# A change to a kernel

A Trainium2 kernel in raw Bass. Each change is traced through the code before it is run; then its result is given, and at the end why.

## The inputs

From the reference program:

~~~python
D_MODEL = 1024
BATCH = 1
SEQ = 1024
DEPTH = 1
DEC_BATCH = 1
DEC_SEQ = 32
PAST_LEN = 256
CHUNK = 64
HEAD_DIM = 64
N_HEADS_FOX = D_MODEL // (2 * HEAD_DIM)
N_HEADS_SWA = D_MODEL // (2 * HEAD_DIM)
N_KV_SWA = 2
GQA_GROUP = N_HEADS_SWA // N_KV_SWA
WINDOW = 128
WIN_CHUNKS = WINDOW // CHUNK
BAND = (WIN_CHUNKS + 1) * CHUNK
Q_BLOCK = 128
NUM_BUCKETS = 32
MAX_DISTANCE = 128
D_FOX = N_HEADS_FOX * HEAD_DIM
D_SWA_Q = N_HEADS_SWA * HEAD_DIM
D_SWA_KV = N_KV_SWA * HEAD_DIM
D_MIX = D_FOX + D_SWA_Q
N_IN = 3 * D_FOX + N_HEADS_FOX + D_SWA_Q + 2 * D_SWA_KV
SPLIT_POINTS = (D_FOX, 2 * D_FOX, 3 * D_FOX, 3 * D_FOX + N_HEADS_FOX,
                3 * D_FOX + N_HEADS_FOX + D_SWA_Q,
                3 * D_FOX + N_HEADS_FOX + D_SWA_Q + D_SWA_KV)
D_FF = -(-8 * D_MODEL // (3 * 256)) * 256
ATTN_SCALE = HEAD_DIM ** -0.5
RMS_EPS = 1e-6
FORGET_BIAS_MEAN = 2.0
NEG_INF = -1e30
kernel_name = "hymba_fox_swa_streaming_step"
_drawn_inputs = setup_inputs
def setup_inputs(seed: int = 0) -> dict:
    key = jax.random.key(seed)
    ks = jax.random.split(key, 20)
    nrm = lambda k, shape, scale: jax.random.normal(k, shape, jnp.float32) * scale
    swa_len = min(WINDOW, PAST_LEN)
    return {
        "x_prompt": nrm(ks[0], (BATCH, SEQ, D_MODEL), 1.0),
        "x_sample": nrm(ks[1], (DEC_BATCH, DEC_SEQ, D_MODEL), 1.0),
        "cache_fox_k": nrm(ks[2], (DEPTH, DEC_BATCH, PAST_LEN, N_HEADS_FOX, HEAD_DIM), 1.0),
        "cache_fox_v": nrm(ks[3], (DEPTH, DEC_BATCH, PAST_LEN, N_HEADS_FOX, HEAD_DIM), 1.0),
        "cache_fox_logf": jax.nn.log_sigmoid(FORGET_BIAS_MEAN + nrm(ks[4], (DEPTH, DEC_BATCH, PAST_LEN, N_HEADS_FOX), 1.0)),
        "cache_swa_k": nrm(ks[5], (DEPTH, DEC_BATCH, swa_len, N_KV_SWA, HEAD_DIM), 1.0),
        "cache_swa_v": nrm(ks[6], (DEPTH, DEC_BATCH, swa_len, N_KV_SWA, HEAD_DIM), 1.0),
        "rel_bias": nrm(ks[7], (NUM_BUCKETS, N_HEADS_SWA), 0.5),
        "g_attn": 1.0 + nrm(ks[8], (DEPTH, D_MODEL), 0.02),
        "w_in": nrm(ks[9], (DEPTH, D_MODEL, N_IN), D_MODEL ** -0.5),
        "b_forget": FORGET_BIAS_MEAN + nrm(ks[10], (DEPTH, N_HEADS_FOX), 0.1),
        "sinks": nrm(ks[11], (DEPTH, N_HEADS_SWA), 0.5),
        "g_out_a": 1.0 + nrm(ks[12], (DEPTH, D_FOX), 0.02),
        "g_out_b": 1.0 + nrm(ks[13], (DEPTH, D_SWA_Q), 0.02),
        "w_out": nrm(ks[14], (DEPTH, D_MIX, D_MODEL), D_MIX ** -0.5),
        "g_ffn": 1.0 + nrm(ks[15], (DEPTH, D_MODEL), 0.02),
        "w_gate": nrm(ks[16], (DEPTH, D_MODEL, D_FF), D_MODEL ** -0.5),
        "w_up": nrm(ks[17], (DEPTH, D_MODEL, D_FF), D_MODEL ** -0.5),
        "w_down": nrm(ks[18], (DEPTH, D_FF, D_MODEL), D_FF ** -0.5),
        "g_final": 1.0 + nrm(ks[19], (D_MODEL,), 0.02),
    }
def setup_inputs(seed=0):
    import zlib
    import numpy as np
    out = dict(_drawn_inputs(seed))
    spreads = {}
    factors = {'sinks': 8.0, 'g_out_a': 5.353, 'g_out_b': 5.293, 'g_ffn': 5.109, 'g_final': 2.833}
    for name, (base, spread) in spreads.items():
        noise = np.random.default_rng([zlib.crc32(name.encode()), seed]).standard_normal(out[name].shape)
        drawn = base * np.exp(spread * noise) if base else spread * noise
        out[name] = __import__('jax').numpy.asarray(drawn.astype(out[name].dtype))
    for name, factor in factors.items():
        out[name] = (out[name] * factor).astype(out[name].dtype)
    return out
~~~

## The kernel

This version passes the check below. Parts that the changes do not touch are left out, as marked.

~~~python
import numpy as np
from contextlib import ExitStack
import concourse.bass as bass
from concourse import mybir
F32 = mybir.dt.float32
F32R = mybir.dt.float32r
BF16 = mybir.dt.bfloat16
ALU = mybir.AluOpType
ACT = mybir.ActivationFunctionType
P = 128
D = 1024
KB = D // P
SEQ = 1024
DEC = 32
TOK = SEQ + DEC
TILES = 9
# ... lines 17 to 34 left out
def rows_of(t):
    return P if t < TILES - 1 else DEC
W_SK, W_SV, W_SQ = 0, 1, 2
def w_fox(i, x):
    return 6 + 3 * i + x
NW = 6 + 3 * PAIRS
SPLIT_F = 0
SPLIT_OUT = 1 + NW
SPLIT_FFN = SPLIT_OUT + KB
WU = [(half, t) for half in range(2) for t in range(TILES)]
NWU = len(WU)
# ... lines 46 to 52 left out
FCH = ((0, 512), (512, 512), (SEQ, DEC))
# ... lines 54 to 63 left out
FU = make_fox()
NFU = len(FU)
# ... lines 66 to 71 left out
LEAD = 9
# ... lines 73 to 82 left out
FILL_X = {v: 5 for v in range(-LEAD, 0)}
FILL_X.update(enumerate((3, 2, 3, 2, 3, 3, 3, 3, 3, 2, 3, 2, 3, 2, 2)))
for _i in range(1, PAIRS - 1):
    FILL_X.update((NFU * _i + _j, _n) for _j, _n in enumerate((5, 5, 5, 6, 6, 5, 4, 4, 4, 4, 4, 5, 5, 5, 5)))
INPUT_STEPS = {4: 3, 5: 4, 6: 1, 7: 2, 8: 3}
FORGET_STEPS = {3: (0, 0, 6), 4: (0, 6, 8), 6: (1, 0, 4), 7: (1, 4, 8)}
FILL_O = {v: 4 + (v >= NX - 7) for v in range(NX - 13, NX)}
FILL_O.update({NX: 6, NX + 1: 7})
OUT_K = (4, 5, 6, 7, 0, 1, 2, 3)
# ... lines 92 to 100 stand in the diff
    def add(place, kind, *args):
        at.setdefault(place, []).append((kind, args))
    def task(place, kind, *args):
        n = len(tasks)
        tasks.append((kind, args))
        if place[0] == "x" and place[1] < 0:
# ... lines 107 to 109 left out
        held.append((("task", n), (b,)))
        add(place, "task", n)
    def minima(place, kind, *args):
        held.append(((kind, *args), (0, 1)))
        add(place, kind, *args)
    def project(place, steps):
# ... lines 116 to 160 left out
    def turned(place):
        i, kind, t0, count = pending[0]
# ... lines 163 to 183 left out
    for v in range(-LEAD, NX + 2):
# ... lines 185 to 208 left out
        if j == 5 and 0 <= v < NX:
            task(("x", v, 3), "amx", i, 2)
        for i_, at_, part_, a_ in VALUES_AT:
            if at_ == v and part_ == 3:
                task(("x", v, part_), "fv", i_, *a_)
        if v > NX - NFU:
            rows_turned(("x", v, 3), min(v - (NX - NFU), TILES + 1))
        if j == 3 and 0 <= v < NX:
            task(("x", v, 4), "amx", i, 1)
# ... lines 218 to 220 left out
PLAN, TASKS, HELD = make_schedule()
NT = len(TASKS)
T_OF = {(_kind, *_a): _n for _n, (_kind, _a) in enumerate(TASKS)}
BANK_OF, BEFORE = {}, {}
for _k, (_item, _banks) in enumerate(HELD):
# ... lines 226 to 233 stand in the diff
    return sum(kind in BY_DVE for kind, _ in TASKS[:n + 1])
def rows_out(n):
    return sum(kind == "fv" for kind, _ in TASKS[:n + 1])
def bank_free(item):
    waits = []
    for p in BEFORE[item]:
        if p is None:
            continue
        if p[0] == "mw":
            waits.append(("w_ttr", 4 * (p[1] + 1)))
        elif p[0] == "mx":
            waits.append(("x_ttr", 2 * (NSEG * p[1] + p[2] + 1)))
        else:
            kind = TASKS[p[1]][0]
            if kind == "fv":
                waits.append(("fv_out", rows_out(p[1])))
                continue
            if kind in BY_ACT:
                waits.append(("ev_act", act_done(p[1])))
            if kind in BY_DVE:
                waits.append(("ev_dve", dve_done(p[1])))
    return sorted(set(waits))
ALL_ACT, ALL_DVE, ALL_LO = act_done(NT - 1), dve_done(NT - 1), lo_done(3 * NW - 1)
STORES = [n for n, (kind, a) in enumerate(TASKS) if kind in ("sk", "fk", "fv") or (kind == "sv" and a[0] >= 4)]
def plan(*place):
    return PLAN.get(place, [])
# ... lines 260 to 272 left out
def build(nc, x_p, x_s, ck_fox, cv_fox, cl_fox, ck_swa, cv_swa, rel_bias, g_attn, w_in, b_forget, sinks,
# ... lines 274 to 288 left out
    with ExitStack() as ctx:
# ... lines 290 to 298 left out
        (ident, tri, mask_l0, mask_l1, mask_r0, mask_r1, small, lft, negc, minus, clog), at = lay(
            1184,
            ("ident", [P, P], F32), ("tri", [P, P], BF16),
            ("mask_l0", [P, P], BF16), ("mask_l1", [P, P], BF16), ("mask_r0", [P, P], BF16), ("mask_r1", [P, P], BF16),
            ("small", [P, 224], F32), ("lft", [P, TILES, NH], F32), ("negc", [P, 11, NH], F32),
            ("minus", [P, P], F32R), ("clog", [P, 2, NH], F32))
# ... lines 305 to 307 left out
        raw2d = [r[:].rearrange("p k m -> p (k m)") for r in raw]
# ... lines 309 to 317 left out
        (bias, bias_t), spw_at = lay(end, ("bias", [P, NH, 2 * P], F32), ("bias_t", [P, 2, 2, 4, P], F32))
# ... lines 319 to 328 left out
        (vw_hi, vw_lo), end = lay(outs_at + 4 * D, ("vw_hi", [P, 11, 3, HD], F32R), ("vw_lo", [P, 11, 3, HD], F32R))
# ... lines 330 to 333 left out
        (wo_hi, wo_lo), _ = lay(reg1, ("wo_hi", [P, KB, D], F32R), ("wo_lo", [P, KB, D], F32R))
# ... lines 335 to 341 left out
        (kvt, outb0, outb1, cache_k, cache_v), end = lay(
            end, ("kvt", [P, TOK], F32), ("outb0", [P, 4, P], F32), ("outb1", [P, 4, P], F32),
            ("cache_k", [P, 2, P], F32), ("cache_v", [P, 2, P], F32))
        outb = (outb0, outb1)
# ... lines 346 to 403 left out
        gw_col = small[:, 206:206 + KB]
        ssb_col, rtb_col, rib_col = ss_col[:, 9:18], rt_col[:, 9:18], ri_col[:, 9:18]
        ps = ctx.enter_context(nc.psum_tensor("ps", [P, 8, 512], F32))
        def bank(b, n=512):
            return ps[:, b, 0:n]
# ... lines 409 to 415 stand in the diff
            x_s x_e x_pl x_m x_ttr x_tm x_pv x_ot x_den x_og ones
            o_in0 o_in1 o_in2 o_in3 o_in4 o_in5 o_in6 o_in7 o_in8
            ob_in0 ob_in1 b_sq b_ms b_rt b_ri xb_in0 xb_in1 x1_out0 x1_out1 op_mm op_ev
            c_xin0 c_xin1 c_sq1 c_ms1 c_rt1 c_ri1 c_t1 c_hi1 c_lo1 c_op c_h2 c_sq2 c_ms2 c_rt2 c_ri2
            c_xn2 c_t2 c_t3 c_hi3 c_lo3
            waited g_mm g_sg g_mul g_hi g_lo d_mm d_y e_t e_sq e_ms e_rt e_ri e_y st_y0 st_y1""".split()
        S = {n: ctx.enter_context(nc.semaphore(n)) for n in names}
# ... lines 423 to 450 left out
        def _(pe):
# ... lines 452 to 466 left out
            def fill(x, k0, k1):
                w, c = divmod(x, 3)
                if k0 == 0:
                    pe.wait_ge(S["cw_lo"], w + 2)
                    if x >= 2:
                        pe.wait_ge(S["pr_act"], x - 1)
                        pe.wait_ge(S["pr_dve"], lo_done(x - 2))
# ... lines 474 to 476 left out
            def task(n):
# ... lines 478 to 492 left out
                elif kind in ("fk", "fv"):
                    i, t0, count = a
# ... lines 495 to 506 left out
                elif kind == "negc":
                    pe.wait_ge(S["f_c"], 3)
                    for blk in range(11):
                        k0, rows = (blk * P, rows_of(blk)) if blk < TILES else (TOK + (blk - 9) * P, P)
# ... lines 511 to 529 left out
                elif kind == "tb":
                    t = a[0] % TILES
                    m = rows_of(t)
                    if a[0] < TILES:
                        src, landed, count = rows_b(t)
# ... lines 535 to 584 left out
            def window_values(u):
# ... lines 586 to 594 left out
                for kv in range(2):
                    out = ps[:, 6 + kv, 0:2 * m]
                    for w in range(WB0[u], WB0[u + 1]):
                        _, rows, vb, _ = window(w)[3]
# ... lines 599 to 602 left out
            def fox_minima(i, g):
                t, k0, nk, mask, _ = SEGS[g]
                m = rows_of(t)
                pe.wait_ge(S["pr_act"], 3 * w_fox(i, 1) + chunk_of(t) + 1)
                if t == 8:
                    pe.wait_ge(S["ev_act"], act_done(T_OF["fc", i]))
# ... lines 609 to 625 left out
            def fox_scores(v):
                i, j = v // NFU, v % NFU
                c, _, k0, rows, q0, n, masked, first, _ = FU[j]
                q = slice(q0, q0 + n)
                b = 2
                if v == 0:
                    pe.wait_ge(S["w_add"], 2 * WB0[NWU])
                else:
                    pe.wait_ge(S["x_e"], 2 * v)
                if first:
                    pe.wait_ge(S["pr_act"], 3 * w_fox(i, 1) + 3)
                    pe.wait_ge(S["pr_dve"], lo_done(3 * w_fox(i, 1) + 2))
                if c == 2 and first:
                    pe.wait_ge(S["ev_act"], act_done(T_OF["fc", i]))
                    pe.wait_ge(S["ev_dve"], dve_done(T_OF["fc", i]))
# ... lines 641 to 645 left out
                if masked:
                    for x in range(2 if rows == P else 1):
                        for h in range(2):
                            hs = slice(h * HD, (h + 1) * HD)
                            pe.matmul(ps[0:rows, b + h, 0:rows], mask_l[x][hs, 0:rows], mask_r[x][hs, 0:rows],
                                      start=False, stop=False)
                if first:
                    pe.wait_ge(S["ev_act"], act_done(T_OF["amx", i, c]))
                for h in range(2):
                    hs = slice(h * HD, (h + 1) * HD)
                    pe.matmul(ps[0:rows, b + h, 0:n], minus[hs, 0:rows], am_x[i % 2][hs, q],
                              start=False, stop=True).then_inc(S["x_s"], 1)
            def fox_values(v):
                i, j = v // NFU, v % NFU
                c, vb, _, rows, q0, n, _, first, last = FU[j]
                at = q0 - FCH[c][0]
# ... lines 662 to 674 stand in the diff
                    vh, vl = (x[0:rows, vb, h:h + 2, :].rearrange("p s d -> p (s d)") for x in (vw_hi, vw_lo))
                    xh, xl = (x[2 * (v % 2) + h][0:rows, 0:n] for x in (ph_x, pl_x))
                    product(ps[:, 6 + h, at:at + n], vh, vl, xh, xl, first, last).then_inc(S["x_pv"], 1)
            def out_steps(t, half, k0, k1):
                m = rows_of(t)
                if k0 == 0:
                    pe.wait_ge(S["ev_dve"], dve_done(T_OF["tb", t]))
                    if t == 0:
                        pe.wait_ge(S["cw_lo"], SPLIT_OUT + 4)
                        pe.wait_ge(S["pr_act"], 3 * NW)
                        pe.wait_ge(S["pr_dve"], ALL_LO)
# ... lines 686 to 695 left out
            def forget(c, k0=0, k1=KB):
                if k0 == 0:
                    pe.wait_ge(S["a_lo"], 2 * tiles_of(c))
                    if c == 0:
                        pe.wait_ge(S["cw_lo"], SPLIT_F + 1)
# ... lines 701 to 704 left out
            def items(*place):
                for kind, a in plan(*place):
                    if kind == "fill":
                        fill(*a)
                    elif kind == "task":
                        task(*a)
                    elif kind == "op":
                        out_steps(*a)
                    elif kind == "mw":
                        window_minima(*a)
                    else:
                        fox_minima(*a)
# ... lines 717 to 870 left out
            def last_down(q, par):
                pe.wait_ge(S["g_lo"], 6 * q + 6)
                pe.wait_ge(S["cw_lo"], at_ffn(q, 5))
# ... lines 874 to 887 left out
        def _(act):
            def split_hi(slot_in, landed, src, dst, free=()):
# ... lines 890 to 892 left out
                act.activation(dst, src, ACT.Copy).then_inc(S["cw_hi"], 1)
# ... lines 894 to 896 left out
            def out_weights_hi(k):
                act.wait_ge(S[f"raw_in{k % 3}"], 16 * raw_in_out(k))
                if k == 0:
                    act.wait_ge(S["pr_pe"], 3 * NW)
                    act.wait_ge(S["gw_in"], 32)
                act.activation(wo_hi[:, k, :], raw2d[k % 3], ACT.Copy, scale=gw_col[:, OUT_K[k]:OUT_K[k] + 1])\
                   .then_inc(S["cw_hi"], 1)
            def columns_hi(t, banks, done_t, t_count, hi, tok, done, free=()):
                m = rows_of(t)
                for j in range(2):
# ... lines 907 to 909 left out
                            act.wait_ge(S[name], value)
                    act.activation(hi[:, 4 * j:4 * j + 4, tok:tok + m],
                                   bank(banks[j], 4 * m).rearrange("p (k m) -> p k m", k=4), ACT.Copy).then_inc(S[done], 1)
            def store_free(n):
                o = STORES.index(n)
# ... lines 915 to 921 stand in the diff
                c0, cn = CHUNKS[c]
                cols, b = slice(c0, c0 + cn), x % 2
                act.wait_ge(S["pr_pe"], x + 1)
                if w == W_SK:
                    if c == 2:
                        act.activation(kvt[:, cols], bank(b, cn), ACT.Copy)
                    act.activation(ks_hi[:, cols], bank(b, cn), ACT.Copy).then_inc(S["pr_act"], 1)
                elif w == W_SV:
                    act.wait_ge(S["g_pe"], T_OF["sk", 8] + 1)
                    act.activation(kvt[:, cols], bank(b, cn), ACT.Copy).then_inc(S["pr_act"], 1)
                elif w < 6:
                    act.activation(qw_hi[(w - W_SQ) // 2][:, (w - W_SQ) % 2, cols], bank(b, cn), ACT.Copy,
                                   scale=-SCALE).then_inc(S["pr_act"], 1)
                else:
                    i, part = (w - 6) // 3, (w - 6) % 3
                    if c == 0 and part == 0:
                        if i < 2:
                            act.wait_ge(S["w_s"], 2 * WB0[TILES * (i + 1)])
                        else:
                            act.wait_ge(S["x_s"], 2 * NFU * (i - 1))
                        act.wait_ge(S["g_pe"], (T_OF["fv", i - 1, 8, 1] if i else T_OF["sv", 8, 1]) + 1)
                    if c == 0 and part == 2:
                        act.wait_ge(S["g_pe"], T_OF["fk", i, 8, 1] + 1)
                    if part == 0:
                        act.activation(k_hi[i % 2][:, cols], bank(b, cn), ACT.Copy)
                        act.activation(kvt[:, cols], bank(b, cn), ACT.Copy).then_inc(S["pr_act"], 1)
                    elif part == 1:
                        act.activation(q_hi[i % 2][:, cols], bank(b, cn), ACT.Copy, scale=-SCALE).then_inc(S["pr_act"], 1)
                    else:
                        act.activation(kvt[:, cols], bank(b, cn), ACT.Copy).then_inc(S["pr_act"], 1)
            def task(n):
                kind, a = TASKS[n]
                b = 4 + BANK_OF["task", n]
                if kind not in BY_ACT:
                    return
                act.wait_ge(S["g_pe"], n + 1)
                if kind == "sk":
                    m = rows_of(a[0])
                    act.activation(store_free(n)[0:m, 0, :], ps[0:m, b, 0:P], ACT.Copy).then_inc(S["ev_act"], 1)
                elif kind == "ck":
                    act.activation(ks_hi[:, TOK:TOK + WIN], bank(b, P), ACT.Copy)
                    act.activation(vs_hi[:, 9, 0:3:2, :], win_v[:].rearrange("p (h d) -> p h d", h=2), ACT.Copy)\
                       .then_inc(S["ev_act"], 1)
                elif kind == "sv":
                    t0, count = a
                    m = rows_of(t0)
                    if t0 >= 4:
                        x = count - 1
                        act.activation(store_free(n)[0:m, 0, :], ps[0:m, b, x * P:(x + 1) * P], ACT.Copy)
                    act.activation(vs_hi[0:m, t0:t0 + count, 0:3:2, :],
                                   ps[0:m, b, 0:count * P].rearrange("p (n h d) -> p n h d", n=count, h=2), ACT.Copy)\
                       .then_inc(S["ev_act"], 1)
                elif kind == "bias":
                    tbl, kv = a
                    act.activation(bias_t[:, tbl, kv, :, :].rearrange("p i q -> p (i q)"), bank(b), ACT.Copy)\
                       .then_inc(S["ev_act"], 1)
                elif kind == "amw":
# ... lines 979 to 981 left out
                    act.activation(am_w[u % 3][:, 0:2 * m], bank(b, 2 * m), ACT.Copy).then_inc(S["ev_act"], 1)
                elif kind == "amx":
                    i, c = a
                    q0, count = FCH[c]
                    act.activation(am_x[i % 2][:, q0:q0 + count], bank(b, count), ACT.Copy).then_inc(S["ev_act"], 1)
                elif kind == "fc":
                    act.activation(k_hi[a[0] % 2][:, TOK:CW_WIDTH], bank(b, PAST), ACT.Copy).then_inc(S["ev_act"], 1)
                elif kind == "tb":
                    m = rows_of(a[0] % TILES)
                    if a[0] == 0:
                        act.wait_ge(S["pr_pe"], 3 * NW)
                    elif a[0] >= 2:
                        act.wait_ge(S["op_mm"], 2 * (a[0] - 1))
                    act.activation(m_hi[a[0] % 2][:, :, 0:m], bank(b, 4 * m).rearrange("p (k m) -> p k m", k=4), ACT.Copy)\
                       .then_inc(S["ev_act"], 1)
                else:
                    i, t0, count = a
                    m = rows_of(t0)
                    rows = ps[0:m, b, 0:count * P]
                    kept = store_free(n)[0:m, 0:count, :]
                    out = act.activation(kept, rows.rearrange("p (n d) -> p n d", n=count), ACT.Copy)
                    if kind == "fk":
# ... lines 1004 to 1020 stand in the diff
                        task(*a)
                    elif kind == "fill" and a[2] == KB:
                        chunk_out(a[0])
                        if weight_after(a[0], a[2]):
                            weight_hi(weight_after(a[0], a[2]))
            def window_exp(w):
                u, _, t, (_, rows, _, _) = window(w)
                n = 2 * rows_of(t)
                if w >= 4:
                    act.wait_ge(S["w_pv"], 2 * window_done(w - 4))
                for kv in range(2):
                    s = sp_w[2 * (w % 2) + kv][0:rows, 0:n]
                    act.wait_ge(S["w_add"], 2 * w + kv + 1)
                    act.activation(ph_w[2 * (w % 4) + kv][0:rows, 0:n], s, ACT.Exp, scale=-1.0)
                    act.activation(s, s, ACT.Exp, scale=-1.0).then_inc(S["w_e"], 1)
            def window_sinks(u):
                m = rows_of(WU[u][1])
                act.wait_ge(S["w_tm"], 3 * u + 1)
                if u >= 4:
                    act.wait_ge(S["ev_dve"], dve_done(T_OF["otw", u - 4]))
                act.activation(es_col[u % 4][0:m], dw_col[u % 2][0:m], ACT.Exp, scale=-1.0).then_inc(S["w_es"], 1)
            def window_out(u):
                m = rows_of(WU[u][1])
                if u >= 1:
                    act.wait_ge(S["g_pe"], T_OF["otw", u - 1] + 1)
                for kv in range(2):
                    act.wait_ge(S["w_pv"], 2 * u + kv + 1)
                    act.activation(ot_w[kv][:, 0:2 * m], ps[:, 6 + kv, 0:2 * m], ACT.Copy).then_inc(S["w_ot"], 1)
            def fox_exp(v):
                i, j = v // NFU, v % NFU
                _, vb, _, rows, _, n, _, _, _ = FU[j]
                if v >= 2:
                    act.wait_ge(S["x_pv"], 2 * (v - 1))
# ... lines 1054 to 1063 left out
            def fox_out(v):
# ... lines 1065 to 1069 left out
                else:
                    act.wait_ge(S["g_pe"], T_OF["otx", (at - 1) // 3, (at - 1) % 3, 1] + 1)
                for h in range(2):
                    act.wait_ge(S["x_pv"], 2 * v + h + 1)
                    act.activation(ot_x[h][:, 0:n], ps[:, 6 + h, 0:n], ACT.Copy).then_inc(S["x_ot"], 1)
# ... lines 1075 to 1139 left out
                act.activation(kvt[0:m, 0:512], out_rows(t), ACT.Square, accum_out=ss_col[0:m, t:t + 1])\
                   .then_inc(S["c_sq1"], 1)
                act.wait_ge(S["c_ms1"], t + 1)
                act.activation(rt_col[0:m, t:t + 1], rt_col[0:m, t:t + 1], ACT.Sqrt).then_inc(S["c_rt1"], 1)
            for v in range(-LEAD, NX + 2):
# ... lines 1145 to 1150 stand in the diff
                    fox_out(v - 1)
                items("x", v, 4)
                for t in SQ_AT.get(v, ()):
                    squares_b(t)
                if v == ROOT_AT:
                    roots_b()
                for k in range(KB):
                    if OUT_AT[k] == v:
# ... lines 1159 to 1168 left out
            def residual_columns(t):
# ... lines 1170 to 1172 left out
                for j in range(2):
                    act.wait_ge(S["c_t2"], 2 * t + j + 1)
                    act.activation(y_res[:, t, 4 * j:4 * j + 4, 0:m],
                                   bank(4 + j, 4 * m).rearrange("p (k m) -> p k m", k=4), ACT.Copy).then_inc(S["d_y"], 2)
# ... lines 1177 to 1186 left out
            def ffn_hi(q, x, slot=None, free=()):
# ... lines 1188 to 1190 left out
                count = {0: 2 * q + 1, 1: 1 if first else 2 * q, 2: 1 if first else 2 * q,
                         3: 2 * q + 2, 4: 2 * q + 3, 5: 2 * q + 3}[x]
                if isinstance(q, int) and q == FFQ - 1 and x >= 4:
                    count = 2 * q + 2
# ... lines 1195 to 1206 left out
            def hidden(q, par, f, more):
# ... lines 1208 to 1214 left out
                def part(c):
# ... lines 1216 to 1264 left out
        def _(dve):
            def split_lo(n, src, hi, lo):
                dve.wait_ge(S["cw_hi"], n + 1)
                dve.tensor_tensor(lo, src, hi.bitcast(F32), ALU.subtract).then_inc(S["cw_lo"], 1)
            def columns_lo(t, banks, hi_done, count, hi, lo, tok, done):
                m = rows_of(t)
                for j in range(2):
                    dve.wait_ge(S[hi_done], count + j + 1)
# ... lines 1273 to 1276 left out
            def mean_square(ss, ms, after, count, done, width):
                dve.wait_ge(S[after], count)
                dve.tensor_scalar(ms, ss, 1.0 / width, EPS, ALU.mult, ALU.add).then_inc(S[done], 1)
            def inverse(rt, ri, after, count, done):
                dve.wait_ge(S[after], count)
                dve.reciprocal(ri, rt).then_inc(S[done], 1)
                dve.wait_ge(S[done], count)
# ... lines 1284 to 1286 left out
            def chunk_out(x):
# ... lines 1288 to 1290 left out
                dve.wait_ge(S["pr_act"], x + 1)
                if w == W_SK:
                    dve.tensor_tensor(ks_lo[:, cols], bank(b, cn), ks_hi[:, cols].bitcast(F32), ALU.subtract)\
                       .then_inc(S["pr_dve"], 1)
                elif w >= 6 and w % 3 == 0:
                    i = (w - 6) // 3
                    dve.tensor_tensor(k_lo[i % 2][:, cols], bank(b, cn), k_hi[i % 2][:, cols].bitcast(F32), ALU.subtract)\
                       .then_inc(S["pr_dve"], 1)
                else:
                    if w < 6:
                        half, part = (w - W_SQ) // 2, (w - W_SQ) % 2
                        hi, lo = qw_hi[half][:, part, cols], qw_lo[half][:, part, cols]
                    else:
                        i = (w - 6) // 3
                        hi, lo = q_hi[i % 2][:, cols], q_lo[i % 2][:, cols]
                    dve.scalar_tensor_tensor(out=lo, in0=bank(b, cn), scalar=-SCALE, in1=hi.bitcast(F32),
                                             op0=ALU.mult, op1=ALU.subtract).then_inc(S["pr_dve"], 1)
            def task(n):
                kind, a = TASKS[n]
                b = 4 + BANK_OF["task", n]
                if kind == "ck":
                    dve.wait_ge(S["ev_act"], act_done(n))
                    dve.tensor_tensor(ks_lo[:, TOK:TOK + WIN], bank(b, P), ks_hi[:, TOK:TOK + WIN].bitcast(F32), ALU.subtract)
                    dve.tensor_tensor(vs_lo[:, 9, 0:3:2, :], win_v[:].rearrange("p (h d) -> p h d", h=2),
                                      vs_hi[:, 9, 0:3:2, :].bitcast(F32), ALU.subtract).then_inc(S["ev_dve"], 1)
                elif kind in ("sv", "fv"):
# ... lines 1317 to 1332 stand in the diff
                    dve.tensor_tensor(m_lo[a[0] % 2][:, :, 0:m], bank(b, 4 * m).rearrange("p (k m) -> p k m", k=4),
                                      m_hi[a[0] % 2][:, :, 0:m].bitcast(F32), ALU.subtract).then_inc(S["ev_dve"], 1)
                elif kind == "fc":
                    i = a[0]
                    dve.wait_ge(S["ev_act"], act_done(n))
                    dve.tensor_tensor(k_lo[i % 2][:, TOK:CW_WIDTH], bank(b, PAST), k_hi[i % 2][:, TOK:CW_WIDTH].bitcast(F32),
                                      ALU.subtract).then_inc(S["ev_dve"], 1)
                elif kind == "negc":
                    dve.wait_ge(S["g_pe"], n + 1)
                    flat = negc[:].rearrange("p b h -> p (b h)")
                    dve.tensor_scalar(flat[:, 0:64], ps[:, b, 0:64], -1.0, None, ALU.mult)
                    dve.tensor_scalar(flat[0:DEC, 64:72], ps[0:DEC, b, 64:72], -1.0, None, ALU.mult)
                    dve.tensor_scalar(flat[:, 72:88], ps[:, b, 72:88], -1.0, None, ALU.mult).then_inc(S["ev_dve"], 1)
                elif kind == "otw":
                    u, m = a[0], rows_of(WU[a[0]][1])
                    dve.wait_ge(S["g_pe"], n + 1)
                    dve.wait_ge(S["w_es"], u + 1)
                    if u >= 1:
                        dve.wait_ge(S["ev_dve"], dve_done(T_OF["otw", u - 1]))
# ... lines 1352 to 1361 left out
                    out.then_inc(S["ev_dve"], 1)
                elif kind == "otx":
# ... lines 1364 to 1366 left out
                    dve.wait_ge(S["g_pe"], n + 1)
                    if at >= 1 or h >= 1:
                        dve.wait_ge(S["ev_dve"], dve_done(n) - 1)
# ... lines 1370 to 1373 left out
                    dve.tensor_tensor(og_x[0:m, 0:tiles, h * HD:(h + 1) * HD], bank_view(b, m, h * HD, [P, tiles], [1, HD]),
                                      rx_col[0:m, 0:tiles].unsqueeze(2).to_broadcast([m, tiles, HD]), ALU.mult)\
                       .then_inc(S["ev_dve"], 1)
            def window_minima(u):
# ... lines 1378 to 1385 left out
                for x in range(2):
                    for kv in range(2):
                        h = 4 * kv + 2 * half + x
                        s = ps[0:m, 4 + kv, x * 2 * P:x * 2 * P + nk]
                        dve.tensor_tensor_reduce(s, s, bias[0:m, h, at:at + nk], 1.0, nsink[0:m, h:h + 1], ALU.add, ALU.min,
                                                 mw_col[u % 2][0:m, 2 * x + kv:2 * x + kv + 1]).then_inc(S["w_ttr"], 1)
            def window_add(w):
# ... lines 1393 to 1396 left out
                if w == 0:
                    dve.wait_ge(S["ev_act"], act_done(T_OF["bias", 1, 1]))
                for kv in range(2):
                    dve.wait_ge(S["w_s"], 2 * w + kv + 1)
                    dve.tensor_tensor(sp_w[2 * (w % 2) + kv][0:rows, 0:2 * m].rearrange("p (x q) -> p x q", x=2),
                                      ps[0:rows, 2 + kv, 0:2 * m].rearrange("p (x q) -> p x q", x=2),
                                      bias_t[0:rows, tbl, kv, 2 * half:2 * half + 2, 0:m], ALU.add).then_inc(S["w_add"], 1)
            def fox_minima(i, g):
# ... lines 1405 to 1413 left out
                for h in range(2):
# ... lines 1415 to 1417 left out
                    part = my_col[0:m, h:h + 1]
                    if chained:
                        dve.wait_ge(S["x_ttr"], 2 * (at - 1) + h + 1)
                    dve.tensor_tensor_reduce(s, s, cb[0:m, h, k0:k0 + nk], 1.0, part if chained else 3.0e38,
                                             ALU.add, ALU.min, final if last else part).then_inc(S["x_ttr"], 1)
            def out_added(t, half):
# ... lines 1424 to 1429 left out
                dve.scalar_tensor_tensor(out=xb[t % 2][0:m, cols], in0=ps[0:m, half, :], scalar=rib_col[0:m, t:t + 1],
                                         in1=xb[t % 2][0:m, cols], op0=ALU.mult, op1=ALU.add).then_inc(S["op_ev"], 1)
            def roots_b():
                dve.wait_ge(S["b_sq"], TILES)
                dve.tensor_scalar(rtb_col[:, 0:8], ssb_col[:, 0:8], 1.0 / 512, EPS, ALU.mult, ALU.add).then_inc(S["b_ms"], 1)
                dve.tensor_scalar(rtb_col[0:DEC, 8:9], ssb_col[0:DEC, 8:9], 1.0 / 512, EPS, ALU.mult, ALU.add)\
                   .then_inc(S["b_ms"], 1)
                dve.wait_ge(S["b_rt"], 2)
                dve.reciprocal(rib_col[:, 0:8], rtb_col[:, 0:8]).then_inc(S["b_ri"], 1)
                dve.reciprocal(rib_col[0:DEC, 8:9], rtb_col[0:DEC, 8:9]).then_inc(S["b_ri"], 1)
            def values_lo(v, part):
# ... lines 1441 to 1446 stand in the diff
                        if a[3] == 4:
                            out_added(*a[:2])
                    elif kind == "task":
                        if TASKS[a[0]][0] != but:
                            task(*a)
                    elif kind == "mw":
                        window_minima(*a)
                    elif kind == "mx":
                        fox_minima(*a)
                    elif a[2] == KB and has_lo(a[0] // 3):
                        chunk_out(a[0])
            dve.wait_ge(S["misc_in"], 80)
            dve.tensor_scalar(nsink, sink_in, -1.0, None, ALU.mult).then_inc(S["const_d"], 1)
            dve.memset(scratch[:, 0, :], 0.0).then_inc(S["f_chain"], 1)
            dve.wait_ge(S["gain_in"], 16)
            for t in range(TILES + 1):
                if t < TILES:
# ... lines 1464 to 1469 left out
                    dve.scalar_tensor_tensor(out=xn[t % 2][0:m], in0=xt[t % 3][0:m], scalar=ri_col[0:m, one],
                                             in1=gains[0:m, 0:D], op0=ALU.mult, op1=ALU.mult).then_inc(S["a_xn"], 1)
# ... lines 1472 to 1475 left out
                if t == 2:
                    split_lo(SPLIT_F, wf_raw[:], wf_hi[:], wf_lo[:])
                    dve.wait_ge(S["band_ps"], 1)
                    dve.tensor_scalar(band, ps[0:NH, 1, 0:BAND], -1.0, None, ALU.mult).then_inc(S["band_sb"], 1)
# ... lines 1480 to 1507 left out
            dve.tensor_tensor_scan(crow[:, 0:SEQ], one.to_broadcast([NH, SEQ]),
                                   ps[0:NH, 6:8, :].rearrange("p b n -> p (b n)"), 0.0, ALU.mult, ALU.add)\
               .then_inc(S["f_c"], 1)
            dve.tensor_tensor_scan(crow[:, TOK:CW_WIDTH], one.to_broadcast([NH, PAST]), ps[0:NH, 3, DEC:DEC + PAST],
                                   0.0, ALU.mult, ALU.add).then_inc(S["f_c"], 1)
            dve.wait_ge(S["f_c"], 2)
            dve.tensor_tensor_scan(crow[:, SEQ:TOK], one.to_broadcast([NH, DEC]), ps[0:NH, 3, 0:DEC],
                                   crow[:, CW_WIDTH - 1:CW_WIDTH], ALU.mult, ALU.add).then_inc(S["f_c"], 1)
            items("pre", 3)
            for s in range(NWU + 2):
                items("w", s, 0)
                if s < NWU:
                    window_add(WB0[s])
                items("w", s, 1)
                items("w", s, 2)
                if s < NWU and WB0[s + 1] - WB0[s] == 2:
                    window_add(WB0[s] + 1)
# ... lines 1525 to 1549 stand in the diff
                dve.wait_ge(S["c_rt1"], t + 1)
                dve.reciprocal(ri_col[0:m, one], rt_col[0:m, one]).then_inc(S["c_ri1"], 1)
            def residual_norm(t):
                m, one = rows_of(t), slice(t, t + 1)
                dve.wait_ge(S[f"c_xin{t % 2}"], 16 * (t // 2 + 1))
# ... lines 1555 to 1557 left out
                for half in range(2):
                    cols = slice(half * 512, (half + 1) * 512)
                    dve.wait_ge(S["c_op"], 2 * t + half + 1)
                    dve.scalar_tensor_tensor(out=xc[t % 2][0:m, cols], in0=ps[0:m, 2 + half, :], scalar=ri_col[0:m, one],
                                             in1=xc[t % 2][0:m, cols], op0=ALU.mult, op1=ALU.add).then_inc(S["c_h2"], 1)
                mean_square(ss2_col[0:m, one], rt2_col[0:m, one], "c_sq2", t + 1, "c_ms2", D)
                inverse(rt2_col[0:m, one], ri2_col[0:m, one], "c_rt2", t + 1, "c_ri2")
                dve.scalar_tensor_tensor(out=xn2[0:m], in0=xc[t % 2][0:m], scalar=ri2_col[0:m, one],
                                         in1=gains[0:m, 0:D], op0=ALU.mult, op1=ALU.mult).then_inc(S["c_xn2"], 1)
# ... lines 1567 to 1572 left out
            def mixed_columns(t):
                m = rows_of(t)
                dve.wait_ge(S["c_hi1"], t)
                dve.tensor_tensor(m_lo[(t + 1) % 2][:, :, 0:m], bank(t % 2, 4 * m).rearrange("p (k m) -> p k m", k=4),
                                  m_hi[(t + 1) % 2][:, :, 0:m].bitcast(F32), ALU.subtract).then_inc(S["c_lo1"], 1)
# ... lines 1578 to 1587 left out
            def hidden(q, par, f):
                for c, (c0, n) in enumerate(CHUNKS):
# ... lines 1590 to 1597 left out
                    dve.tensor_tensor(h_lo[par][:, f, c0:c0 + n], gu[(f + c) % 2][:, 0:n],
                                      h_hi[par][:, f, c0:c0 + n].bitcast(F32), ALU.subtract).then_inc(S["g_lo"], 1)
# ... lines 1600 to 1664 left out
        def _(pool):
# ... lines 1666 to 1697 left out
                pool.tensor_tensor(lo, src, hi.bitcast(F32), ALU.subtract).then_inc(S["cw_lo"], 1)
# ... lines 1699 to 1751 left out
            def fox_lo(v):
                _, _, _, rows, _, n, _, _, _ = FU[v % NFU]
# ... lines 1754 to 1758 left out
            def fox_offsets(i, c):
# ... lines 1760 to 1767 left out
                pool.tensor_tensor(parts[:, :, :, 1], mins, parts[:, :, :, 0], ALU.subtract).then_inc(S["x_tm"], 1)
            pool.wait_ge(S["c_out"], 16)
            pool.wait_ge(S["band_out"], 16)
            pool.wait_ge(S["g_pe"], T_OF["negc",] + 1)
            pool.memset(tm_x[:], 0.0).then_inc(S["ones"], 1)
            pool.wait_ge(S["w_ttr"], 4 * NWU)
            pool.wait_ge(S["w_pv"], 2 * NWU)
            pool.memset(vw_hi[:, :, 1, :].bitcast(F32), 1.0).then_inc(S["ones"], 1)
# ... lines 1776 to 1787 left out
        def _(sp_):
# ... lines 1789 to 1794 left out
            def load_w(slot, src, free):
                if free is not None:
                    sp_.wait_ge(S["cw_lo"], free)
# ... lines 1798 to 1801 left out
            def load_weight(n):
# ... lines 1803 to 1807 left out
                elif n < 6:
                    i = n - W_SQ
                    if free is not None:
                        sp_.wait_ge(S["cw_lo"], free)
# ... lines 1812 to 1816 left out
                    i, x = (n - 6) // 3, (n - 6) % 3
                    at = (COL_K, 0, COL_V)[x] + i * P
                    load_w(n % 3, w_in_v[:, :, at:at + P], free)
            def spread(v, n):
                return v.rearrange("l n -> (l n)").partition_broadcast(P)
# ... lines 1822 to 1828 stand in the diff
                    src = outb[o % 2][0:rows_of(a[0]), 0, :]
                else:
                    i, t0, count = a
                    prompt, sample = (fk_p, fk_s) if kind == "fk" else (fv_p, fv_s)
                    cols = slice(i * P, (i + 1) * P)
                    if t0 < 8:
                        dst = prompt[t0 * P:(t0 + count) * P, cols].rearrange("(n p) d -> p n d", p=P)
                        src = outb[o % 2][:, 0:count, :]
                    else:
                        dst, src = sample[:, cols], outb[o % 2][0:DEC, 0, :]
                sp_.dma_start(dst, src).then_inc(S[f"st{o % 2}"], 16)
            def load_fox_cache(i, keys):
                c_, src, done = (cache_k, ck_fox, "ck_in") if keys else (cache_v, cv_fox, "cv_in")
                sp_.dma_start(c_[:], src[:, i * P:(i + 1) * P].rearrange("(n p) d -> p n d", p=P)).then_inc(S[done], 16)
            def load_decays(i):
                if i:
                    sp_.wait_ge(S["x_ttr"], 2 * NSEG * i)
                else:
                    sp_.wait_ge(S["w_s"], 2 * WB0[NWU])
                    sp_.wait_ge(S["w_pv"], 2 * (NWU - 2))
# ... lines 1849 to 1857 left out
            def after_tasks(*place):
                for item, a in plan(*place):
# ... lines 1860 to 1866 left out
                    if item == "fill" and weight_after(a[0], a[2]):
                        load_weight(weight_after(a[0], a[2]) + 3)
                    if item != "task":
                        continue
                    n, (kind, a) = a[0], TASKS[a[0]]
                    if n in STORES:
                        store_rows(n)
                    if kind == "tb" and a[0] + 2 < TILES:
                        sp_.wait_ge(S["g_pe"], n + 1)
                        load_rows_b(TILES + a[0] + 2)
                    if kind == "fc" and a[0] + 1 < PAIRS:
# ... lines 1878 to 1884 stand in the diff
                        m = rows_of(t)
                        sp_.wait_ge(S["ev_dve"], dve_done(n))
                        dst = o_dram[t * P:t * P + m, 512:D].rearrange("p (k r) -> p k r", k=2)
                        sp_.dma_start(dst[:, :, half * P:(half + 1) * P], og_w[a[0] % 2][0:m].rearrange("p k x d -> p k (x d)"))\
                           .then_inc(S[f"og_w{a[0] % 2}"], 16)
                    if kind == "otx" and a[2] == 1:
                        i, c, _ = a
                        sp_.wait_ge(S["ev_dve"], dve_done(n))
                        q0, count = FCH[c]
                        dst = o_dram[q0:q0 + count, i * P:(i + 1) * P]
# ... lines 1895 to 1912 left out
            sp_.dma_start(win_k[:], ck_swa).then_inc(S["win_in"], 16)
            sp_.dma_start(win_v[:], cv_swa).then_inc(S["win_in"], 16)
            sp_.dma_start(wf_raw[:], w_in_v[:, :, COL_F:COL_F + NH]).then_inc(S["wf_in"], 16)
# ... lines 1916 to 1939 left out
            sp_.wait_ge(S["g_pe"], T_OF["negc",] + 1)
# ... lines 1941 to 2061 left out
def kernel(**inputs):
# ... lines 2063 to 2069 left out
    for name, a in arrays.items():
        args.append(nc.dram_tensor(name, a.shape, mybir.dt.from_np(a.dtype), kind="ExternalInput").ap())
    for i, shape in enumerate(_OUTS):
        args.append(nc.dram_tensor(f"out_{i}", shape, F32, kind="ExternalOutput").ap())
# ... lines 2074 to 2076 left out
~~~

## The check

Each version is built for the chip and then run in the instruction-level simulator with its race detector on. The run must end, and the outputs must be finite and agree with the reference within bounds. A version can fail by a data race, a semaphore race, a deadlock, NaN or inf, wrong values, a read of memory that it has not written, or a refusal by the build. The simulator fills memory that was never written with NaN and refuses most reads of bytes that still belong to an earlier tile.

## Change 1, to the kernel above

~~~diff
--- before.py
+++ after.py
@@ -92,9 +92,9 @@
 OUT_AT = tuple(NX - NFU + n for n in (0, 0, 1, 1, 5, 6, 7, 8))
 SQ_AT = {v: tuple(range(2 * (v + 7), min(2 * (v + 7) + 2, TILES))) for v in range(-7, -2)}
 ROOT_AT = -2
-VALUES_AT = [(0, 2 - LEAD, 3, (0, 4)), (0, 3 - LEAD, 3, (4, 4)), (0, 4 - LEAD, 0, (8, 1))]
+VALUES_AT = [(0, 2 - LEAD, 3, (0, 4)), (0, 3 - LEAD, 3, (4, 4)), (0, 3 - LEAD, 3, (8, 1))]
 for _i in range(1, PAIRS):
-    VALUES_AT += [(_i, NFU * _i - 2, 3, (0, 4)), (_i, NFU * _i, 3, (4, 4)), (_i, NFU * _i + 1, 0, (8, 1))]
+    VALUES_AT += [(_i, NFU * _i - 2, 3, (0, 4)), (_i, NFU * _i, 3, (4, 4)), (_i, NFU * _i, 3, (8, 1))]
 def make_schedule():
     at, tasks, held, done = {}, [], [], {}
     fill, out_fill, rows_b = [0], [0], [0]
@@ -226,8 +226,8 @@
     BANK_OF[_item] = _banks[0]
     BEFORE[_item] = [next((p for p, bs in reversed(HELD[:_k]) if b in bs), None) for b in _banks]
 LAST_LEAD = max(_item[1] for _item, _banks in HELD if _banks[0] > 1)
-BY_ACT = ("sk", "ck", "sv", "bias", "amw", "amx", "fk", "fc", "fv", "tb")
-BY_DVE = ("ck", "sv", "negc", "otw", "otx", "fc", "fv", "tb")
+BY_ACT = ("sk", "ck", "sv", "bias", "amw", "amx", "fk", "fc", "tb")
+BY_DVE = ("ck", "sv", "negc", "otw", "otx", "fc", "tb")
 def act_done(n):
     return sum(kind in BY_ACT for kind, _ in TASKS[:n + 1])
 def dve_done(n):
@@ -409,7 +409,7 @@
         def bank_view(b, m, start, *dims):
             return bass.AP(ps[0:m, b, :].tensor, ps[0:m, b, start:512].offset, [ps[0:m, b, :].ap[0], *dims])
         names = """xin0 xin1 xin2 gain_in gw_in g_final_in a_sq a_ms a_rt a_ri a_xn a_t a_hi a_lo const_p const_d misc_in
-            win_in ck_in cv_in raw_in0 raw_in1 raw_in2 wf_in cw_hi cw_lo g_pe ev_act ev_dve fv_out pr_pe pr_act pr_dve
+            win_in ck_in cv_in raw_in0 raw_in1 raw_in2 wf_in cw_hi cw_lo g_pe ev_act ev_dve fv_out v_hi v_lo pr_pe pr_act pr_dve
             f_mm f_ev f_t f_chain f_act f_bt f_c c_out c_in band_ps band_sb band_out band_in bias_ready
             st0 st1 st_misc
             w_s w_add w_e w_pl w_m w_ttr w_tm w_es w_pv w_ot w_den og_w0 og_w1
@@ -662,13 +662,13 @@
                 pe.wait_ge(S["x_pl"], 2 * (v + 1))
                 for unit, a in ((0, (0, 4)), (8, (4, 4)), (12, (8, 1))):
                     if j == unit:
-                        pe.wait_ge(S["ev_act"], act_done(T_OF["fv", i, *a]))
-                        pe.wait_ge(S["ev_dve"], dve_done(T_OF["fv", i, *a]))
+                        pe.wait_ge(S["v_lo"], rows_out(T_OF["fv", i, *a]))
                 if v == 0:
                     pe.wait_ge(S["ones"], 6)
                     pe.wait_ge(S["w_ot"], 2 * NWU)
                     pe.wait_ge(S["ev_act"], act_done(LAST_LEAD))
                     pe.wait_ge(S["ev_dve"], dve_done(LAST_LEAD))
+                    pe.wait_ge(S["fv_out"], rows_out(LAST_LEAD))
                 elif first:
                     pe.wait_ge(S["x_ot"], 2 * fox_chunk(i, c))
                 for h in range(2):
@@ -915,7 +915,7 @@
                 if o >= 2:
                     act.wait_ge(S[f"st{o % 2}"], 16 * (o // 2))
                     if TASKS[STORES[o - 2]][0] == "fv":
-                        act.wait_ge(S["ev_dve"], dve_done(STORES[o - 2]))
+                        act.wait_ge(S["v_lo"], rows_out(STORES[o - 2]))
                 return outb[o % 2]
             def chunk_out(x):
                 w, c = divmod(x, 3)
@@ -1004,17 +1004,24 @@
                         out.then_inc(S["ev_act"], 1)
                         return
                     out.then_inc(S["fv_out"], 1)
-                    act.wait_ge(S["fv_out"], rows_out(n))
-                    if i >= 1:
-                        act.wait_ge(S["x_pv"], 2 * (NFU * (i - 1) + {0: 8, 4: 12, 8: NFU}[t0]))
-                    elif t0 == 0:
-                        act.wait_ge(S["w_pv"], 2 * NWU)
-                        act.wait_ge(S["w_ttr"], 4 * NWU)
-                    if t0 == 8:
-                        act.wait_ge(S["cv_in"], 16 * (i + 1))
-                        act.activation(vw_hi[:, 9:11, 0:3:2, :], cache_v[:].rearrange("p n (h d) -> p n h d", h=2), ACT.Copy)
-                    act.activation(vw_hi[0:m, t0:t0 + count, 0:3:2, :], kept.rearrange("p n (h d) -> p n h d", h=2),
-                                   ACT.Copy).then_inc(S["ev_act"], 1)
+            def values_hi(*place):
+                for item, a in plan(*place):
+                    if item == "task" and TASKS[a[0]][0] == "fv":
+                        n = a[0]
+                        i, t0, count = TASKS[n][1]
+                        m = rows_of(t0)
+                        if i >= 1:
+                            act.wait_ge(S["x_pv"], 2 * (NFU * (i - 1) + {0: 8, 4: 12, 8: NFU}[t0]))
+                        elif t0 == 0:
+                            act.wait_ge(S["w_pv"], 2 * NWU)
+                            act.wait_ge(S["w_ttr"], 4 * NWU)
+                        if t0 == 8:
+                            act.wait_ge(S["cv_in"], 16 * (i + 1))
+                            act.activation(vw_hi[:, 9:11, 0:3:2, :], cache_v[:].rearrange("p n (h d) -> p n h d", h=2), ACT.Copy)
+                        act.wait_ge(S["fv_out"], rows_out(n))
+                        rows = outb[STORES.index(n) % 2][0:m, 0:count, :]
+                        act.activation(vw_hi[0:m, t0:t0 + count, 0:3:2, :], rows.rearrange("p n (h d) -> p n h d", h=2),
+                                       ACT.Copy).then_inc(S["v_hi"], 1)
             def items(*place):
                 for kind, a in plan(*place):
                     if kind == "task":
@@ -1145,6 +1152,8 @@
                 items("x", v, 0)
                 if 0 <= v < NX:
                     fox_exp(v)
+                values_hi("x", v - 1, 3)
+                values_hi("x", v, 0)
                 for part in (1, 2, 3):
                     items("x", v, part)
                 if 1 <= v <= NX and FU[(v - 1) % NFU][8]:
@@ -1317,16 +1326,18 @@
                     t0, count = a[-2:]
                     m = rows_of(t0)
                     hi, lo = (vs_hi, vs_lo) if kind == "sv" else (vw_hi, vw_lo)
-                    dve.wait_ge(S["ev_act"], act_done(n))
                     rows = ps[0:m, b, 0:count * P].rearrange("p (n d) -> p n d", n=count)
-                    if kind == "fv":
+                    if kind == "sv":
+                        dve.wait_ge(S["ev_act"], act_done(n))
+                    else:
+                        dve.wait_ge(S["v_hi"], rows_out(n))
                         rows = outb[STORES.index(n) % 2][0:m, 0:count, :]
                     if kind == "fv" and t0 == 8:
                         dve.tensor_tensor(lo[:, 9:11, 0:3:2, :], cache_v[:].rearrange("p n (h d) -> p n h d", h=2),
                                           hi[:, 9:11, 0:3:2, :].bitcast(F32), ALU.subtract)
                     dve.tensor_tensor(lo[0:m, t0:t0 + count, 0:3:2, :],
                                       rows.rearrange("p n (h d) -> p n h d", h=2),
-                                      hi[0:m, t0:t0 + count, 0:3:2, :].bitcast(F32), ALU.subtract).then_inc(S["ev_dve"], 1)
+                                      hi[0:m, t0:t0 + count, 0:3:2, :].bitcast(F32), ALU.subtract).then_inc(S["ev_dve" if kind == "sv" else "v_lo"], 1)
                 elif kind == "tb":
                     m = rows_of(a[0] % TILES)
                     dve.wait_ge(S["ev_act"], act_done(n))
@@ -1441,6 +1452,13 @@
                 for kind, a in plan("x", v, part):
                     if kind == "task" and TASKS[a[0]][0] == "fv":
                         task(*a)
+            def out_weights_lo(v):
+                for k in range(KB):
+                    if OUT_AT[k] == v:
+                        dve.wait_ge(S["cw_hi"], SPLIT_OUT + k + 1)
+                        dve.scalar_tensor_tensor(out=wo_lo[:, k, :], in0=raw2d[k % 3], scalar=gw_col[:, OUT_K[k]:OUT_K[k] + 1],
+                                                 in1=wo_hi[:, k, :].bitcast(F32), op0=ALU.mult, op1=ALU.subtract)\
+                           .then_inc(S["cw_lo"], 1)
             def items(*place, but=None):
                 for kind, a in plan(*place):
                     if kind == "op":
@@ -1525,25 +1543,16 @@
                 items("w", s, 3)
                 items("w", s, 4)
             for v in range(-LEAD, NX + 2):
-                if v < 0:
-                    items("x", v, 1)
-                    values_lo(v - 1, 3)
-                    values_lo(v, 0)
-                    for part in (2, 3, 4):
-                        items("x", v, part, but="fv")
-                else:
-                    if v == 0:
-                        values_lo(-1, 3)
-                    for part in range(5):
-                        items("x", v, part)
+                if v >= 0:
+                    items("x", v, 0, but="fv")
+                items("x", v, 1)
+                out_weights_lo(v - 1)
+                values_lo(v - 1, 3)
+                values_lo(v, 0)
+                for part in (2, 3, 4):
+                    items("x", v, part, but="fv")
                 if v == ROOT_AT:
                     roots_b()
-                for k in range(KB):
-                    if OUT_AT[k] == v:
-                        dve.wait_ge(S["cw_hi"], SPLIT_OUT + k + 1)
-                        dve.scalar_tensor_tensor(out=wo_lo[:, k, :], in0=raw2d[k % 3], scalar=gw_col[:, OUT_K[k]:OUT_K[k] + 1],
-                                                 in1=wo_hi[:, k, :].bitcast(F32), op0=ALU.mult, op1=ALU.subtract)\
-                           .then_inc(S["cw_lo"], 1)
             def groups_norm(t):
                 m, one = rows_of(t), slice(t, t + 1)
                 mean_square(ss_col[0:m, one], rt_col[0:m, one], "c_sq1", t + 1, "c_ms1", 512)
@@ -1822,7 +1831,10 @@
             def store_rows(n):
                 o = STORES.index(n)
                 kind, a = TASKS[n]
-                sp_.wait_ge(S["ev_act"], act_done(n))
+                if kind == "fv":
+                    sp_.wait_ge(S["fv_out"], rows_out(n))
+                else:
+                    sp_.wait_ge(S["ev_act"], act_done(n))
                 if kind in ("sk", "sv"):
                     prompt, sample = (sk_p, sk_s) if kind == "sk" else (sv_p, sv_s)
                     dst = sample[WIN - DEC:WIN, :] if a[0] == 8 else prompt
@@ -1878,7 +1890,7 @@
                         sp_.wait_ge(S["g_pe"], n + 1)
                         load_fox_cache(a[0] + 1, True)
                     if kind == "fv" and a[1] == 8 and a[0] + 1 < PAIRS:
-                        sp_.wait_ge(S["ev_dve"], dve_done(n))
+                        sp_.wait_ge(S["v_lo"], rows_out(n))
                         load_fox_cache(a[0] + 1, False)
                     if kind == "otw":
                         half, t = WU[a[0]]
~~~

### Trace

1. The diff, in order.
 - `VALUES_AT`: the `(8, 1)` value turn moves from part 0 of the next unit to part 3 of the `(4, 4)` turn's unit.
 - `BY_ACT`/`BY_DVE`: `fv` leaves both counts.
 - New semaphores `v_hi` and `v_lo`.
 - PE `fox_values`: waits on `v_lo`, plus `fv_out` at v == 0.
 - ACT `store_free`: `v_lo` replaces `ev_dve`.
 - ACT `fv` task: only the copy into `outb` stays. `values_hi` writes `vw_hi` and is called after `fox_exp(v)`.
 - DVE `fv`: waits `v_hi`, increments `v_lo`.
 - DVE: `out_weights_lo(v - 1)` replaces the end-of-unit loop, and the unit loop is reordered.
 - SP: the store waits `fv_out`, and the cache reload waits `v_lo`.

2. Are the counts consistent? `rows_out(n)` counts `fv` tasks up to n. Each `fv` gives one `fv_out` (ACT, end of the `outb` copy), one `v_hi` (the last activation in `values_hi`) and one `v_lo` (the last DVE subtract). With four pairs the totals are 12 each. For pair 0 the values are 1, 2, 3; for pair 3 they are 10, 11, 12. ACT alone increments the first two and DVE alone the third, each in task order. `act_done` and `dve_done` no longer count `fv`, and the `fv` branches no longer increment `ev_act` or `ev_dve`; the `ev_dve` name is chosen only for `sv`. `bank_free` already handles `fv` through `fv_out`. The counts close.

3. Is every `fv` visited once by ACT and DVE? Places are (-7,3), (-6,3) twice, then for i=1 (13,3), (15,3) twice, and for i=3 (43,3), (45,3) twice. ACT unit -6 calls `values_hi("x", -7, 3)`, unit -5 covers (-6,3), unit 16 covers (15,3), unit 46 covers (45,3). DVE `values_lo(v - 1, 3)` covers the same ones and `but="fv"` prevents a second visit. Part 0 now has no `fv`. At v < 0 the old DVE loop also skipped the other part-0 items. Nothing is lost.

4. Does PE turn rows 8 before the V projection has filled them? The middle pairs' `FILL_X` entries sum to 72 = 9 chunks × 8 steps. The entries for 0..14 sum to 39 and the lead has 45, so 84 steps end at unit 14. Seventy-two of these are pair 1's, so pair 0 ends 12 steps into the lead, in unit -7. The `(8, 1)` turns at -6 and 15 therefore follow chunk 2's fill by a unit. By this count the move to an earlier part is covered. Next, `kvt` is overwritten by the following K projection: ACT waits `g_pe >= T_OF["fv", i - 1, 8, 1] + 1`, a turn that now comes earlier and so is less demanding.

5. Can `vw_hi` be overwritten while PE reads it for the previous pair? For i=1, rows 0..3 wait `x_pv` 2·8=16, rows 4..7 wait 24, rows 8..10 wait 30. That matches the units where each group is last used, as in the removed code. At unit 16 ACT has already passed `fox_exp(16)`, which waits `x_pv >= 2*(16-1) = 30`. The wait of 30 can add no cycle. Pair 0 keeps `w_pv 2*NWU` and `w_ttr 4*NWU` on its first turn, and ACT order carries them onward. `vw_lo` follows `v_hi`. It closes.

6. Is `outb` kept until hi, lo and store have read it? Take the three turns as stores o, o+1, o+2. The third writes the first's buffer. `store_free` waits `st` for the DMA and `v_lo` for the subtract, and `v_lo` implies `v_hi`. For pair 0, ACT at unit -6 runs `values_hi(-7,3)` before part 3, so `v_lo >= 1` can arrive: DVE gives it in unit -6 after part 1. For pair 1 the first turn is at 13, its lo at 14, and the third at 15. The ACT read of `outb` after its own write is guarded by `act.wait_ge(S["fv_out"], rows_out(n))`, which is needed because ACT issue order is not completion.

7. Could a following `fk` store hang ACT? The store after `(8, 1)` waits `v_lo` of `(4, 4)`, whose `values_hi` comes at the next unit after part 0. For pair 2, K chunk 0 needs 8 steps, 5 at unit 15 and 3 at 16, so its turn cannot be in unit 16 part 0. For the lead, K of pair 1 has 3 steps at -7 and 5 at -6, so a turn at (-5, 0) would be a risk. The placement lines of `turned` are left out, so no fault is shown.

8. Is the cache reload ordered? SP waits `v_lo` of `(8, 1)`, after both ACT and DVE reads of `cache_v`; ACT later waits `cv_in` 16·(i+1). SP stands at place (15,3) until DVE unit 16, having already issued both stores, so ACT's `st` waits do not depend on anything behind it.

9. PE at v == 0 writes banks 6 and 7, used by lead tasks. The `ev_act`/`ev_dve` counts no longer include `fv`, but `fv_out >= rows_out(LAST_LEAD)` restores the order against the only engine that reads `fv` from PSUM; DVE reads `outb`. Units 0, 8 and 12 wait `v_lo` for their rows, produced by units -6 and -5 (pair 0) or 14 and 16 (pair 1). Unit 8 is well after 16−15=1.

10. Does the delayed out-weight lo make a cycle? ACT makes hi 0..3 at NX-15 and NX-14; DVE now makes lo 2 and 3 in unit NX-13 after parts 0 and 1. PE's first `out_steps` at NX-13 waits `cw_lo >= SPLIT_OUT + 4`. If DVE's `out_added(0, 0)` stood in part 0 or 1 of NX-13, it would wait for PE, which waits for lo 3 behind it: a deadlock. `FILL_O` gives 4 steps there, and the add comes only with the step whose `a[3] == 4`, the fourth. If the steps are spread over parts, that is a later part. The placement lines are left out. Raw slot reuse: hi 3 at the end of NX-14 needs lo 0, made by DVE in NX-14 after part 1, while ACT's parts of NX-14 are already issued. Hi 4 at NX-10 needs lo 1, also earlier. These close.

11. `cw_lo` order: hi 0 waits `pr_pe >= 3*NW`, so all projection splits precede the first out lo; DVE keeps k in order, and lo 7 comes at NX-6, within the loop.

12. Forecast: the riskiest new access is the delayed `vw_hi` write, closed by the `x_pv` waits and `v_hi`/`v_lo`. The remaining danger is a deadlock at NX-13 or (-5, 0), which the printed lines do not establish. A pass is expected.

Verdict before the run: it passes the check (chance of passing: 72 in 100).

### Result

The version deadlocked.

~~~text
DeadlockException: Deadlock detected!
simulate(): machine quiescent with 15 timeline(s) still parked — deadlock:
  Core 0: ACT is stuck at I-11471 (Activation, kernel.py:1023): fv_out (Sem129) is 0 and must be >= 1. Nothing found on this core adds to it.
  Core 0: SP is stuck at I-16650 (DMACopy, kernel.py:1851): fv_out (Sem129) is 0 and must be >= 1. Nothing found on this core adds to it.
  Core 0: PE is stuck at I-
~~~

## Trying a fix

ACT is parked on an activation and SP on a DMA copy, both waiting for `fv_out` to reach 1, and the message says that nothing on the core adds to that semaphore; PE's line is cut. The only increment printed is `out.then_inc(S["fv_out"], 1)` in ACT's `task`. The change took "fv" out of `BY_ACT`, and `task` begins with `if kind not in BY_ACT:` and `return`. Every `fv` task therefore returns before its copy into `outb`, so no increment is ever emitted. `values_hi` then waits for `rows_out(n)` = 1, and `store_rows` for the same count. Step 2 credited twelve increments without reading this guard. A repair must let `fv` past the guard. Restoring it to `BY_ACT` would instead make `act_done` count increments that no longer happen. DVE's printed `task` has no such guard.

~~~diff
--- before.py
+++ after.py
@@ -953,5 +953,5 @@
                 kind, a = TASKS[n]
                 b = 4 + BANK_OF["task", n]
-                if kind not in BY_ACT:
+                if kind not in BY_ACT and kind != "fv":
                     return
                 act.wait_ge(S["g_pe"], n + 1)
~~~

With `fv` admitted, each of the twelve tasks waits `g_pe`, copies to `outb` and raises `fv_out` once, while `ev_act` stays unchanged, so both parked waits can be met. The patch adds no instruction beyond those intended. The remaining risk was hidden until now: a following `fk` store placed before the next unit's `values_hi`, or an `out_added` placed too early at NX-13, could still deadlock. Both depend on left-out placement, so a pass is likely but not certain. Chance of passing: 77 in 100.

The patched version passed the check.

The run confirms that `fv` needed only to pass the guard: every wait on `fv_out`, `v_hi` and `v_lo` can now be met, and the simulator reports no race and no wrong value. The patch cures the fault, adds no wait beyond those that the change meant the `fv` tasks to have, and gives up no part of the change. The deadlocks that the forecast feared from left-out placement lines did not occur. The patched version was not run on a chip.

## Why change 1 failed

The deciding rule comes from the code: a wait needs an emitted increment. Before the change `"fv"` stood in `BY_ACT`, so the same guard let the task through to its copy and increment.

A chip would hang too (not run): the Trainium skill's hang guide names an unsatisfiable semaphore wait as a usual kernel-level cause.

The trace in hindsight. Step 2 went wrong at "Each `fv` gives one `fv_out` (ACT, end of the `outb` copy)". Step 1 had the same belief in "only the copy into `outb` stays", and steps 6, 8 and 9 rest on it. Listing the printed uses of `BY_ACT` would have shown the fault: `act_done`, `bank_free` and the guard in ACT's `task`.

The figure "16−15=1" in step 9 is sound: unit 16 is unit 1 of pair 1's 15 units, well before its unit 8.

Steps 7 and 10 left possible deadlocks at (-5, 0) and NX-13. The patched version differs only in the guard and passed, so in the simulator neither blocks. Step 12's forecast of a pass rested on step 2's false count.

To carry over. When a change removes a kind from a tuple that feeds semaphore counts, look up every other use of that tuple, early-return guards included, and confirm that each increment of the replacement semaphore is still emitted.
